# A change to a kernel

A Trainium2 kernel in Tile for eight cores. Each change is traced through the code before it is run; then its result is given, and at the end why.

## The reference

~~~python
import jax, jax.numpy as jnp
from jax import lax
import numpy as np
D_MODEL = 1024
BATCH = 1
SEQ = 512
DEPTH = 1
PLE_DIM = 256
CONV_WIDTH = 1024
CONV_K = 3
N_HEADS = 4
QK_DIM = 1024
V_DIM = 2048
DK = QK_DIM // N_HEADS
DV = V_DIM // N_HEADS
CHUNK = 64
EPS = 1e-6
SPLIT_SIZES = (CONV_WIDTH, CONV_WIDTH, CONV_WIDTH, CONV_WIDTH,
               QK_DIM, QK_DIM, V_DIM, V_DIM, V_DIM, N_HEADS, N_HEADS,
               D_MODEL, D_MODEL)
N_IN = sum(SPLIT_SIZES)
SPLIT_POINTS = tuple(int(s) for s in np.cumsum(SPLIT_SIZES)[:-1])
kernel_name = "hybrid_shortconv_mlstm_gated_merge"
def rmsnorm(x, g):
    xf = x.astype(jnp.float32)
    y = xf * lax.rsqrt(jnp.mean(xf * xf, axis=-1, keepdims=True) + EPS)
    return (y * g.astype(jnp.float32)).astype(x.dtype)
def causal_short_conv(u, w, b):
    s = u.shape[1]
    up = jnp.pad(u, ((0, 0), (CONV_K - 1, 0), (0, 0)))
    y = up[:, 0:s] * w[0]
    for j in range(1, CONV_K):
        y = y + up[:, j:j + s] * w[j]
    return y + b
def mlstm_chunkwise(q, k, v, i_raw, f_raw):
    bsz, s = q.shape[0], q.shape[1]
    nc = s // CHUNK
    f32 = jnp.float32
    def to_chunks(t):
        return t.astype(f32).reshape(bsz, nc, CHUNK, N_HEADS, -1).transpose(1, 0, 3, 2, 4)
    def gate_chunks(t):
        return t.astype(f32).reshape(bsz, nc, CHUNK, N_HEADS).transpose(1, 0, 3, 2)
    qc = to_chunks(q) * (DK ** -0.5)
    kc = to_chunks(k)
    vc = to_chunks(v)
    lic = gate_chunks(i_raw)
    lfc = jax.nn.log_sigmoid(gate_chunks(f_raw))
    mask = jnp.tril(jnp.ones((CHUNK, CHUNK), dtype=bool))
    def step(carry, xs):
        c_st, n_st, m_st = carry
        qq, kk, vv, li, lf = xs
        bcum = jnp.cumsum(lf, axis=-1)
        dmat = bcum[..., :, None] - bcum[..., None, :] + li[..., None, :]
        dmat = jnp.where(mask, dmat, -jnp.inf)
        a = bcum + m_st[..., None]
        m_row = jnp.maximum(a, jnp.max(dmat, axis=-1))
        sc = jnp.einsum('bhld,bhsd->bhls', qq, kk) * jnp.exp(dmat - m_row[..., None])
        inter = jnp.exp(a - m_row)
        num = (jnp.einsum('bhls,bhsv->bhlv', sc, vv)
               + inter[..., None] * jnp.einsum('bhld,bhdv->bhlv', qq, c_st))
        den = jnp.sum(sc, axis=-1) + inter * jnp.einsum('bhld,bhd->bhl', qq, n_st)
        h = num / jnp.maximum(jnp.abs(den), jnp.exp(-m_row))[..., None]
        b_last = bcum[..., -1]
        g = b_last[..., None] - bcum + li
        m_new = jnp.maximum(b_last + m_st, jnp.max(g, axis=-1))
        w = jnp.exp(g - m_new[..., None])
        decay = jnp.exp(b_last + m_st - m_new)
        c_new = decay[..., None, None] * c_st + jnp.einsum('bhsd,bhsv->bhdv', kk * w[..., None], vv)
        n_new = decay[..., None] * n_st + jnp.einsum('bhs,bhsd->bhd', w, kk)
        return (c_new, n_new, m_new), h
    init = (jnp.zeros((bsz, N_HEADS, DK, DV), f32),
            jnp.zeros((bsz, N_HEADS, DK), f32),
            jnp.full((bsz, N_HEADS), -jnp.inf, f32))
    _, hs = lax.scan(step, init, (qc, kc, vc, lic, lfc))
    return hs.transpose(1, 0, 3, 2, 4).reshape(bsz, s, N_HEADS, DV)
def setup_float32(seed: int = 0) -> dict:
    key = jax.random.key(0)
    ks = jax.random.split(key, 16)
    nrm = jax.random.normal
    f32 = jnp.float32
    x = nrm(ks[0], (BATCH, SEQ, D_MODEL), f32)
    p = nrm(ks[1], (DEPTH, BATCH, SEQ, PLE_DIM), f32)
    g_mix = 1.0 + 0.02 * nrm(ks[2], (DEPTH, D_MODEL), f32)
    w_in = nrm(ks[3], (DEPTH, D_MODEL, N_IN), f32) * D_MODEL ** -0.5
    conv_w = nrm(ks[4], (DEPTH, CONV_K, CONV_WIDTH), f32) * CONV_K ** -0.5
    conv_b = 0.02 * nrm(ks[5], (DEPTH, CONV_WIDTH), f32)
    w_a_out = nrm(ks[6], (DEPTH, CONV_WIDTH, D_MODEL), f32) * CONV_WIDTH ** -0.5
    gb_noise = 0.1 * nrm(ks[7], (DEPTH, 2 * N_HEADS), f32)
    f_offset = jnp.concatenate([jnp.zeros((N_HEADS,), f32), jnp.linspace(3.0, 6.0, N_HEADS, dtype=f32)])
    b_gates = gb_noise + f_offset
    g_head = 1.0 + 0.02 * nrm(ks[8], (DEPTH, V_DIM), f32)
    w_b_out = nrm(ks[9], (DEPTH, V_DIM, D_MODEL), f32) * V_DIM ** -0.5
    w_o = nrm(ks[10], (DEPTH, D_MODEL, D_MODEL), f32) * D_MODEL ** -0.5
    g_ple = 1.0 + 0.02 * nrm(ks[11], (DEPTH, D_MODEL), f32)
    w_ple_gate = nrm(ks[12], (DEPTH, D_MODEL, D_MODEL), f32) * D_MODEL ** -0.5
    w_ple = nrm(ks[13], (DEPTH, PLE_DIM, D_MODEL), f32) * PLE_DIM ** -0.5
    g_final = 1.0 + 0.02 * nrm(ks[14], (D_MODEL,), f32)
    return {"x": x, "p": p, "g_mix": g_mix, "w_in": w_in, "conv_w": conv_w,
            "conv_b": conv_b, "w_a_out": w_a_out, "b_gates": b_gates,
            "g_head": g_head, "w_b_out": w_b_out, "w_o": w_o, "g_ple": g_ple,
            "w_ple_gate": w_ple_gate, "w_ple": w_ple, "g_final": g_final}
def reference_float32(x, p, g_mix, w_in, conv_w, conv_b, w_a_out, b_gates, g_head,
              w_b_out, w_o, g_ple, w_ple_gate, w_ple, g_final):
    bsz, s = x.shape[0], x.shape[1]
    for l in range(DEPTH):
        hn = rmsnorm(x, g_mix[l])
        proj = jnp.einsum('bsd,de->bse', hn, w_in[l])
        (xa, ba, ca, za, q, k, v, o, zb, ig, fg, ga, gb) = jnp.split(proj, SPLIT_POINTS, axis=-1)
        ya = ba * causal_short_conv(ca * xa, conv_w[l], conv_b[l])
        ya = jnp.einsum('bsc,cd->bsd', ya * jax.nn.silu(za), w_a_out[l])
        ig = ig + b_gates[l, :N_HEADS]
        fg = fg + b_gates[l, N_HEADS:]
        hb = mlstm_chunkwise(q.reshape(bsz, s, N_HEADS, DK), k.reshape(bsz, s, N_HEADS, DK),
                             v.reshape(bsz, s, N_HEADS, DV), ig, fg)
        hb = rmsnorm(hb, g_head[l].reshape(N_HEADS, DV)).reshape(bsz, s, V_DIM).astype(x.dtype)
        yb = jax.nn.sigmoid(o) * hb * jax.nn.silu(zb)
        yb = jnp.einsum('bsv,vd->bsd', yb, w_b_out[l])
        merged = jax.nn.sigmoid(ga) * ya + jax.nn.sigmoid(gb) * yb
        x = x + jnp.einsum('bsd,de->bse', merged, w_o[l])
        gate = jax.nn.sigmoid(jnp.einsum('bsd,de->bse', rmsnorm(x, g_ple[l]), w_ple_gate[l]))
        x = x + gate * jnp.einsum('bsp,pd->bsd', p[l], w_ple[l])
    return rmsnorm(x, g_final)
_drawn_inputs = setup_float32
def setup_float32(seed=0):
    import zlib
    import numpy as np
    out = dict(_drawn_inputs(seed))
    spreads = {}
    factors = {'g_mix': 4.185,
     'conv_b': 44.696,
     'g_head': 64.0,
     'g_ple': 64.0,
     'g_final': 8.251,
     'p': 8.0,
     'w_ple_gate': 8.0,
     'w_ple': 8.0}
    for name, (base, spread) in spreads.items():
        noise = np.random.default_rng([zlib.crc32(name.encode()), seed]).standard_normal(out[name].shape)
        drawn = base * np.exp(spread * noise) if base else spread * noise
        out[name] = __import__('jax').numpy.asarray(drawn.astype(out[name].dtype))
    for name, factor in factors.items():
        out[name] = (out[name] * factor).astype(out[name].dtype)
    return out
def setup_inputs():
    return {k: jnp.asarray(v).astype(jnp.bfloat16) for k, v in setup_float32(0).items()}
def reference(**inputs):
    out = reference_float32(**{k: v.astype(jnp.float32) for k, v in inputs.items()})
    return jax.tree.map(lambda v: v.astype(jnp.bfloat16), out)
~~~

## The kernel

This version passes the check below.

~~~python
import math
from contextlib import ExitStack
import concourse.bass as bass
from concourse import mybir
from concourse.libnrt import PhysicalAddress, get_dma_mask_from_physical, logical_to_physical_core_id
F32 = mybir.dt.float32
F16 = mybir.dt.float16
BF16 = mybir.dt.bfloat16
ACT = mybir.ActivationFunctionType
OP = mybir.AluOpType
AX = mybir.AxisListType
ALL = ("core_a", "core_b", "hbm")
S, D, KB, TB, TL = 512, 1024, 8, 4, 64
EPS = 1e-6
NF = 11
NWARM = 11
OFF = dict(xa=0, ba=1024, ca=2048, za=3072, q=4096, k=5120, v=6144, o=8192, zb=10240,
           gates=12288, ga=12296, gb=13320)
def peer(arm, r):
    phys = logical_to_physical_core_id(arm.logical - arm.logical % 8 + r, arm.node_id_4, trn_type="TRN2")
    return PhysicalAddress.from_phys(phys), get_dma_mask_from_physical(int(arm) % 128, phys)
def send(cc, sem, arm, r, dst, src):
    pa, mask = peer(arm, r)
    cc.remote_dma(dst, src, remote_sem=sem, pid=pa.pnc, routing_id=pa.rid, dma_engine_mask=mask)
def input_shard_spec():
    return {
        "p": (None, None, ALL, None),
        "conv_w": (None, None, ALL),
        "conv_b": (None, ALL),
        "g_head": (None, ALL),
    }
def kernel(tc, ins, outs):
    nc = tc.nc
    pe, dve, act, pool, sp = nc.tensor, nc.vector, nc.scalar, nc.gpsimd, nc.sync
    ET = mybir.EngineType
    out = outs[0]
    win = ins["w_in"][0].rearrange("(k p) n -> p k n", p=128)
    ALLC = [list(range(8))]
    def after(later, earlier):
        tc.add_manual_dep(later.ins, earlier.ins.name,
                          mybir.DependencyInfo(mybir.DependencyClass.Sync, mybir.DependencyReason.DATA),
                          reason="load order")
    with ExitStack() as st:
        cp = st.enter_context(tc.sbuf_pool(name="const", bufs=1))
        wp = st.enter_context(tc.sbuf_pool(name="wts", bufs=1))
        bp = st.enter_context(tc.sbuf_pool(name="big", bufs=1))
        kp = st.enter_context(tc.sbuf_pool(name="work", bufs=2))
        pp = st.enter_context(tc.psum_pool(name="psum", bufs=8))
        st.enter_context(tc.manual_schedule(engines={ET.PE, ET.SP, ET.DVE, ET.Activation}))
        w1 = ExitStack()
        w1p = w1.enter_context(tc.sbuf_pool(name="w1", bufs=1))
        def psum(shape=(128, 512), dt=F32):
            return pp.tile(list(shape), dt, name="ps", tag="ps")
        def ft(nm, shape=(128, S)):
            return kp.tile(list(shape), F32, name=nm, tag="f", bufs=NF)
        u_snd = bp.tile([128, 8, 2, 2 * TL], BF16, name="u_snd")
        u_rcv = bp.tile([128, 8, 2, 2 * TL], BF16, name="u_rcv")
        yb_snd = bp.tile([128, 4, TL], BF16, name="yb_snd")
        yb_rcv = bp.tile([128, 4, TL], BF16, name="yb_rcv")
        ya_snd = bp.tile([128, 8, TL], BF16, name="ya_snd")
        ya_rcv = bp.tile([128, 8, TL], BF16, name="ya_rcv")
        sg_snd = bp.tile([128, 8, 2, TL], BF16, name="sg_snd")
        sg_rcv = bp.tile([128, 8, 2, TL], BF16, name="sg_rcv")
        st_snd = bp.tile([128, TB], F32, name="st_snd")
        st_rcv = bp.tile([128, 8, TB], F32, name="st_rcv")
        o_snd = bp.tile([TL, D], BF16, name="o_snd")
        qk = bp.tile([128, 2, 2, S], F16, name="qk")
        cst = ExitStack()
        cc = cst.enter_context(tc.collective(replica_groups=ALLC, sems=6,
                                            shared_outs=[qk[:], yb_rcv[:], u_rcv[:], ya_rcv[:], sg_rcv[:], st_rcv[:]]))
        xt = w1p.tile([128, TB, D], BF16, name="xt")
        gmx = cp.tile([8, 128], BF16, name="gmx")
        def load_x(tb):
            sp.dma_start(out=xt[:, tb, :], in_=ins["x"][0, tb * 128:(tb + 1) * 128, :])
        for tb in range(3):
            load_x(tb)
            if tb == 0:
                sp.dma_start(out=gmx[:], in_=ins["g_mix"][0].rearrange("(a b) -> a b", b=128))
        act.preload_act_table_set("natural_log_exp_and_others")
        def index(eng):
            pid = nc.partition_id(engines=[ET.SP, ET.Activation]) if eng is sp else eng.partition_id()
            return pid, (pid >> 1).with_bounds(min_val=0, max_val=3), (pid & 1).with_bounds(min_val=0, max_val=1)
        pid, hd, par = index(sp)
        par_act = par
        wgt = wp.tile([128, KB, D], BF16, name="f_wg")
        xT = wgt[:, 0:4, :].rearrange("p a (b t) -> p (a b) t", t=S).bitcast(F16)
        loads = []
        def chain(ins_, depth):
            if len(loads) >= depth:
                after(ins_, loads[-depth])
            loads.append(ins_)
        wv = w1p.tile([128, KB, 264], BF16, name="wv")
        voff = OFF["v"] + pid * 256
        for k in (slice(0, 4), slice(4, 8)):
            sp.dma_start(out=wv[:, k, 0:256], in_=win[:, k, bass.ds(voff, 256)])
            sp.dma_start(out=wv[:, k, 256:264], in_=win[:, k, OFF["gates"]:OFF["gates"] + 8])
            if k.start == 0:
                load_x(3)
        bgb = cp.tile([128, 8], BF16, name="bgb")
        sp.dma_start(out=bgb[:], in_=ins["b_gates"][0:1, :].to_broadcast([128, 8]))
        def load_w(nm, off, n):
            w = w1p.tile([128, KB, n], BF16, name="w_" + nm)
            chain(sp.dma_start(out=w[:], in_=win[:, :, bass.ds(off, n)]), 4)
            return w
        wqk = load_w("qk", OFF["q"] + par * 1024 + hd * 256, 256)
        wo_ = load_w("o", OFF["o"] + pid * 256, 256)
        wzb = load_w("zb", OFF["zb"] + pid * 256, 256)
        vecs = cp.tile([128, 128], BF16, name="vecs")
        dve.memset(vecs[:], 0.0)
        sp.dma_start(out=vecs[0:8, :], in_=ins["g_ple"][0].rearrange("(a b) -> a b", b=128))
        sp.dma_start(out=vecs[8:11, :], in_=ins["conv_w"][0])
        sp.dma_start(out=vecs[11:12, :], in_=ins["conv_b"][:, :])
        sp.dma_start(out=vecs[12:14, :], in_=ins["g_head"][0].rearrange("(a b) -> a b", b=128))
        sp.dma_start(out=vecs[14:22, :], in_=ins["g_final"][:].rearrange("(a b) -> a b", b=128))
        GPLE, CW, CB, GH, GF = 0, 8, 11, 12, 14
        wcv = {n: load_w(n, OFF[n] + pid * 128, 128) for n in ("xa", "ca", "za", "ba")}
        wgg = load_w("gg", OFF["ga"] + par * 1024 + hd * 256, 256)
        pown = cp.tile([TL, 256], BF16, name="pown")
        sp.dma_start(out=pown[:], in_=ins["p"][0, 0])
        wple = wp.tile([128, 2, D], BF16, name="wple")
        chain(sp.dma_start(out=wple[:], in_=ins["w_ple"][0].rearrange("(k p) n -> p k n", p=128)), 3)
        def load_full(nm, src, kb, w=None):
            if w is None:
                w = wp.tile([128, kb, D], BF16, name="f_" + nm)
            v = src.rearrange("(k p) n -> p k n", p=128)
            for i in range(kb):
                chain(sp.dma_start(out=w[:, i, :], in_=v[:, i, :]), 4)
            return w
        mine, other = par * 512, ((pid + 1) & 1) * 512
        wb = wp.tile([128, 16, 512], BF16, name="f_wb")
        wa = wp.tile([128, 8, D], BF16, name="f_wa")
        wo = wp.tile([128, 8, D], BF16, name="f_wo")
        vb, va, vo = [ins[n][0].rearrange("(k p) n -> p k n", p=128) for n in ("w_b_out", "w_a_out", "w_o")]
        for i in range(0, 16, 2):
            chain(sp.dma_start(out=wb[:, i:i + 2, :], in_=vb[:, i:i + 2, bass.ds(mine, 512)]), 4)
        for h in range(2):
            for i in range(0, 8, 2):
                chain(sp.dma_start(out=wa[:, i:i + 2, h * 512:(h + 1) * 512],
                                   in_=va[:, i:i + 2, bass.ds((mine, other)[h], 512)]), 4)
        for j in range(8):
            row = (mine, other)[j // 4] + (j % 4) * 128
            chain(sp.dma_start(out=wo[:, j, :], in_=ins["w_o"][0][bass.ds(row, 128), :]), 4)
        warm = cp.tile([128, 512], BF16, name="warm")
        dve.memset(warm[:], 0.0)
        nhalf = cp.tile([128, 4], F32, name="nhalf")
        dve.memset(nhalf[:], -0.5)
        def ident(dt, nm):
            t = cp.tile([128, 128], dt, name=nm)
            dve.memset(t[:], 0.0)
            pool.affine_select(out=t[:], in_=t[:], compare_op=OP.not_equal, fill=1.0, base=0,
                               pattern=[[-1, 128]], channel_multiplier=1)
            return t
        idb = ident(BF16, "idb")
        id16 = ident(F16, "id16")
        id32 = ident(F32, "id32")
        mask = cp.tile([128, 128], F32, name="mask")
        dve.memset(mask[:], 0.0)
        pool.affine_select(out=mask[:], in_=mask[:], compare_op=OP.is_ge, fill=-1e30, base=0,
                           pattern=[[1, 128]], channel_multiplier=-1)
        tri = cp.tile([128, 128], BF16, name="tri")
        dve.memset(tri[:], 1.0)
        pool.affine_select(out=tri[:], in_=tri[:], compare_op=OP.is_ge, fill=0.0, base=0,
                           pattern=[[1, 128]], channel_multiplier=-1)
        ones32 = cp.tile([128, 512], F32, name="ones32")
        dve.memset(ones32[:], 1.0)
        onesb = cp.tile([128, 128], BF16, name="onesb")
        dve.memset(onesb[:], 1.0)
        epsc = cp.tile([128, 1], F32, name="epsc")
        dve.memset(epsc[:], EPS)
        ups = kp.tile([128, S + 2], F32, name="ups", bufs=1)
        dve.memset(ups[:, 0:2], 0.0)
        _, hd_dve, par_dve = index(dve)
        wps = psum()
        def warmup(n):
            for i in range(n):
                pe.matmul(wps[:], lhsT=warm[:, 0:128], rhs=warm[:], start=True, stop=True)
        warmup(5)
        gmp = psum((128, 8), BF16)
        pe.transpose(gmp[:], gmx[:], idb[0:8, 0:8])
        gmT = cp.tile([128, 8], F32, name="gmT")
        ss = kp.tile([128, TB], F32, name="ss", bufs=1)
        rr = kp.tile([128, TB], F32, name="rr", bufs=1)
        hT = bp.tile([128, KB, S], F16, name="hT")
        rb = kp.tile([128, S], F16, name="rb", bufs=1)
        vsb = bp.tile([128, TB, 256], F16, name="vsb")
        gr = kp.tile([128, TB, 8], F32, name="gr", bufs=1)
        r16 = kp.tile([128, TB], F16, name="r16", bufs=1)
        def sumsq(tb):
            junk = kp.tile([128, D], BF16, name="junk", tag="f", bufs=NF)
            act.activation(junk[:], xt[:, tb, :], ACT.Square, accum_out=ss[:, tb:tb + 1])
        def norm_r(tb):
            dve.tensor_scalar(rr[:, tb:tb + 1], ss[:, tb:tb + 1], 1.0 / D, EPS, op0=OP.mult, op1=OP.add)
            pool.tensor_tensor(rr[:, tb:tb + 1], rr[:, tb:tb + 1], nhalf[:, 0:1], op=OP.pow)
        def tr(tb, h):
            ps = psum((128, 4, 128))
            for k in range(4):
                kb = h * 4 + k
                pe.matmul(ps[:, k, :], lhsT=xt[:, tb, kb * 128:(kb + 1) * 128], rhs=idb[:],
                          start=True, stop=True)
            return ps
        def evac(tb, h, ps, eng):
            if eng is dve:
                dve.tensor_tensor(xT[:, h * 4:h * 4 + 4, tb * 128:(tb + 1) * 128], ps[:],
                                  gmT[:, h * 4:h * 4 + 4].unsqueeze(2).to_broadcast([128, 4, 128]), op=OP.mult)
            else:
                for k in range(4):
                    act.activation(xT[:, h * 4 + k, tb * 128:(tb + 1) * 128], ps[:, k, :], ACT.Copy,
                                   scale=gmT[:, h * 4 + k:h * 4 + k + 1])
        def vproj(tb, ps, k0, k1):
            for kb in range(k0, k1):
                pe.matmul(ps[:], lhsT=xT[:, kb, tb * 128:(tb + 1) * 128], rhs=wv[:, kb, :],
                          start=kb == 0, stop=kb == KB - 1)
        def gevac(tb, ps):
            dve.scalar_tensor_tensor(out=gr[:, tb, :], in0=ps[:, 256:264], scalar=rr[:, tb:tb + 1], in1=bgb[:],
                                     op0=OP.mult, op1=OP.add)
        def vevac(tb, ps):
            act.activation(vsb[:, tb, :], ps[:, 0:256], ACT.Copy, scale=rr[:, tb:tb + 1])
        il = kp.tile([128, 2, TB], F32, name="il", bufs=1)
        fr = kp.tile([128, TB], F32, name="fr", bufs=1)
        fa = kp.tile([128, TB], F32, name="fa", bufs=1)
        def gate_a():
            dve.tensor_copy(fr[:], gr[:, :, bass.ds(hd_dve + 4, 1)].squeeze(2))
            dve.tensor_copy(il[:, 0, :], gr[:, :, bass.ds(hd_dve, 1)].squeeze(2))
            act.activation(fa[:], fr[:], ACT.Abs)
            act.activation(fa[:], fa[:], ACT.Exp, scale=-1.0)
            act.activation(fa[:], fa[:], ACT.Ln, bias=1.0)
        def rrow(tb):
            pe.matmul(rbp[:, tb * 128:(tb + 1) * 128], lhsT=r16[:, tb:tb + 1].to_broadcast([128, 128]), rhs=id16[:],
                      start=True, stop=True)
        def scale_h(kb, eng=dve):
            eng.tensor_tensor(hT[:, kb, :], xT[:, kb, :], rb[:], op=OP.mult)
        for tb in range(TB):
            sumsq(tb)
        dve.tensor_copy(gmT[:], gmp[:])
        t0 = tr(0, 0), tr(0, 1)
        evac(0, 0, t0[0], dve)
        evac(0, 1, t0[1], dve)
        pe.matmul(wps[:, 0:256], lhsT=warm[:, 0:128], rhs=warm[:, 0:256], start=True, stop=True)
        t1 = tr(1, 0), tr(1, 1)
        norm_r(0)
        evac(1, 0, t1[0], dve)
        evac(1, 1, t1[1], dve)
        t2 = tr(2, 0), tr(2, 1)
        norm_r(1)
        evac(2, 0, t2[0], dve)
        v = [psum((128, 264)) for _ in range(2)]
        vproj(0, v[0], 0, 4)
        vproj(1, v[1], 0, 4)
        t3 = tr(3, 0), tr(3, 1)
        norm_r(2)
        evac(2, 1, t2[1], dve)
        evac(3, 1, t3[1], act)
        v += [psum((128, 264)) for _ in range(2)]
        rbp = psum()
        vproj(2, v[2], 0, 4)
        norm_r(3)
        evac(3, 0, t3[0], dve)
        dve.tensor_copy(r16[:], rr[:])
        vproj(0, v[0], 4, 8)
        vproj(1, v[1], 4, 8)
        vproj(2, v[2], 4, 8)
        for tb in range(TB):
            rrow(tb)
        act.copy(rb[:, 0:256], rbp[:, 0:256])
        act.copy(rb[:, 256:], rbp[:, 256:])
        for kb in (6, 7):
            scale_h(kb, pool)
        gevac(0, v[0])
        vevac(0, v[0])
        gevac(1, v[1])
        vevac(1, v[1])
        vproj(3, v[3], 0, 8)
        scale_h(0)
        gevac(2, v[2])
        vevac(2, v[2])
        gevac(3, v[3])
        gate_a()
        vevac(3, v[3])
        scale_h(1)
        scale_h(2)
        def split(col, nm):
            t = kp.tile([128, 2, TB], BF16, name=nm, bufs=1)
            dve.tensor_copy(t[:, 0, :], col)
            dve.tensor_tensor(t[:, 1, :], col, t[:, 0, :], op=OP.subtract)
            return t
        def rows(ps, t):
            for tb in range(TB):
                n = t.shape[1]
                for i in range(n):
                    pe.matmul(ps[:, tb * 128:(tb + 1) * 128], lhsT=t[:, i, tb:tb + 1].to_broadcast([128, 128]),
                              rhs=idb[:], start=i == 0, stop=i == n - 1)
        def proj(w, j=0, also={}, src=hT):
            ps = psum()
            for kb in range(KB):
                if kb in also:
                    also[kb]()
                pe.matmul(ps[:], lhsT=w[:, kb, j * 128:(j + 1) * 128], rhs=src[:, kb, :],
                          start=kb == 0, stop=kb == KB - 1)
            return ps
        dve.scalar_tensor_tensor(out=il[:, 1, :], in0=fr[:], scalar=0.0, in1=fa[:],
                                 op0=OP.min, op1=OP.subtract)
        lf2 = split(il[:, 1, :], "lf2")
        def gate_cols():
            for i in range(2):
                pe.matmul(fps[:], lhsT=tri[:], rhs=lf2[:, i, :], start=i == 0, stop=False, skip_group_check=True)
            for n in range(1, TB):
                for i in range(2):
                    pe.matmul(fps[:, n:], lhsT=onesb[:], rhs=lf2[:, i, 0:TB - n], start=False,
                              stop=n == TB - 1 and i == 1, skip_group_check=True)
        fps = psum((128, TB))
        Fcol = kp.tile([128, TB], F32, name="Fcol", bufs=1)
        g = kp.tile([128, TB], F32, name="g", bufs=1)
        gc = kp.tile([128, TB], F32, name="gc", bufs=1)
        gps = psum()
        scale_h(3)
        ps = proj(wqk, 0, src=xT)
        gate_cols()
        scale_h(4)
        dve.tensor_copy(Fcol[:], fps[:])
        dve.tensor_tensor(g[:], il[:, 0, :], Fcol[:], op=OP.subtract)
        g2 = split(g[:], "g2")
        dve.tensor_scalar(gc[:], g[:], -math.log(16.0), None, op0=OP.add)
        scale_h(5)
        dve.tensor_tensor(qk[:, bass.ds(par_dve, 1), 0, :].squeeze(1), ps[:], rb[:], op=OP.mult)
        ps = proj(wqk, 1, also={5: lambda: rows(gps, g2)})
        act.copy(qk[:, bass.ds(par_act, 1), 1, :].squeeze(1), ps[:])
        wg = load_full("wg", ins["w_ple_gate"][0], 8, wgt)
        M = ft("M")
        dve.tensor_tensor_scan(M[:], ones32[:], gps[:], -3.0e38, op0=OP.mult, op1=OP.max)
        nM = ft("nM", (128, TB, 128))
        dve.tensor_tensor(nM[:], mask[:].unsqueeze(1).to_broadcast([128, TB, 128]),
                          M[:].rearrange("p (a b) -> p a b", b=128), op=OP.subtract)
        for arm in tc.SwitchCoreId([ET.Pool], n=128):
            me = arm.logical % 8
            send(cc, cc.sems[4], arm, me ^ 1, qk[:, me & 1], qk[:, me & 1])
            cc.wait_inc(cc.sems[4], bin(peer(arm, me ^ 1)[1]).count("1"), acquire=[qk[:]])
        qT, kT = qk[:, 0], qk[:, 1]
        xown = bp.tile([128, D], BF16, name="xown")
        dve.tensor_copy(xown[:], xt[:, bass.ds(hd_dve, 1), :].squeeze(1))
        xsel = cp.tile([128, TL], BF16, name="xsel")
        dve.tensor_copy(xsel[:], idb[:, bass.ds(par_dve * TL, TL)])
        W = []
        for j in range(TB):
            w = ft("W%d" % j, (128, S - 128 * j))
            act.activation(w[:, 0:128], nM[:, j, :], ACT.Exp, bias=gc[:, j:j + 1])
            if j < TB - 1:
                act.activation(w[:, 128:], M[:, (j + 1) * 128:], ACT.Exp, bias=gc[:, j:j + 1], scale=-1.0)
            W.append(w)
        Mcol = kp.tile([128, TB], F32, name="Mcol", bufs=1)
        for j in range(TB):
            jk = kp.tile([128, 128], F32, name="jk")
            dve.scalar_tensor_tensor(out=jk[:], in0=M[:, j * 128:(j + 1) * 128], scalar=1.0, in1=id32[:],
                                     op0=OP.mult, op1=OP.mult, accum_out=Mcol[:, j:j + 1])
        dve.tensor_tensor(Mcol[:], Mcol[:], Fcol[:], op=OP.add)
        em = kp.tile([128, TB], F32, name="em", bufs=1)
        act.activation(em[:], Mcol[:], ACT.Exp, scale=-1.0)
        vps = psum((128, 128), BF16)
        pe.transpose(vps[:], vecs[:], idb[:])
        vec = cp.tile([128, 26], F32, name="vec")
        dve.tensor_copy(vec[:], vps[:, 0:26])
        gh4 = cp.tile([128, 2], F32, name="gh4")
        dve.tensor_scalar(gh4[:], vec[:, GH:GH + 2], 0.25, None, op0=OP.mult)
        to, tz, Bn = [None] * 2, [None] * 2, [None] * 2
        def gate_o(b, also={}):
            ps = proj(wo_, b, also=also)
            to[b] = ft("to")
            act.activation(to[b][:], ps[:], ACT.Tanh, scale=0.5)
        def gate_z(b, ps):
            tz[b] = ft("tz")
            act.activation(tz[b][:], ps[:], ACT.Tanh, scale=0.5)
        def gate_m(b, ps):
            dve.scalar_tensor_tensor(out=to[b][:], in0=to[b][:], scalar=1.0, in1=ps[:], op0=OP.add, op1=OP.mult)
            dve.scalar_tensor_tensor(out=tz[b][:], in0=tz[b][:], scalar=1.0, in1=to[b][:], op0=OP.add, op1=OP.mult)
        def gate_n(b):
            Bn[b] = ft("Bn")
            dve.scalar_tensor_tensor(out=Bn[b][:], in0=nps[b][:], scalar=gh4[:, b:b + 1], in1=tz[b][:],
                                     op0=OP.mult, op1=OP.mult)
        gate_o(0)
        pz = proj(wzb, 0)
        gate_z(0, pz)
        P = []
        def scores():
            for j in range(TB):
                n = S - 128 * j
                sps = psum((128, n))
                for d in range(2):
                    pe.matmul(sps[:], lhsT=kT[:, d, j * 128:(j + 1) * 128], rhs=qT[:, d, j * 128:],
                              start=d == 0, stop=d == 1)
                pj = kp.tile([128, n], BF16, name="P%d" % j, bufs=1)
                dve.tensor_tensor(pj[:], sps[:], W[j][:], op=OP.mult)
                P.append(pj)
            gate_m(0, pz)
        gate_o(1, {2: scores})
        nps = [psum(), psum()]
        sqs = []
        for b in range(2):
            for j in range(TB):
                pe.matmul(nps[b][:, j * 128:], lhsT=vsb[:, j, b * 128:(b + 1) * 128], rhs=P[j][:],
                          start=j == 0, stop=j == TB - 1)
            sq = kp.tile([128, S], BF16, name="sq")
            act.activation(sq[:], nps[b][:], ACT.Square, scale=512.0 ** -0.5)
            sqs.append(sq)
        sqt = kp.tile([128, S], BF16, name="sqt", bufs=1)
        dps = psum((128, 2, TB))
        Pt = kp.tile([128, 384], BF16, name="Pt", bufs=1)
        pool.tensor_tensor(Pt[:], P[0][:, 128:], P[1][:], op=OP.add)
        pool.tensor_tensor(Pt[:, 128:], Pt[:, 128:], P[2][:], op=OP.add)
        pool.tensor_tensor(Pt[:, 256:], Pt[:, 256:], P[3][:], op=OP.add)
        for tb in range(TB):
            pe.matmul(dps[:, 0, tb:tb + 1], lhsT=Pt[:, (tb - 1) * 128:tb * 128] if tb else P[0][:, 0:128],
                      rhs=onesb[:, 0:1], start=True, stop=True)
        da = kp.tile([128, TB], F32, name="da", bufs=1)
        act.activation(da[:], dps[:, 0, :], ACT.Abs)
        dve.tensor_tensor(da[:], da[:], em[:], op=OP.max)
        dm2 = kp.tile([128, TB], F32, name="dm2", bufs=1)
        dve.scalar_tensor_tensor(out=dm2[:], in0=da[:], scalar=0.5 * EPS, in1=da[:], op0=OP.mult, op1=OP.mult)
        pool.tensor_tensor(sqt[:], sqs[0][:], sqs[1][:], op=OP.add)
        gate_n(0)
        qps = psum((128, TB))
        def ssq():
            for tb in range(TB):
                pe.matmul(qps[:, tb:tb + 1], lhsT=sqt[:, tb * 128:(tb + 1) * 128], rhs=onesb[:, 0:1],
                          start=True, stop=True)
        pz = proj(wzb, 1)
        gate_z(1, pz)
        ps = proj(wcv["xa"], also={0: ssq})
        dve.tensor_tensor(st_snd[:], qps[:], dm2[:], op=OP.add)
        inc = cc.remote_dma_broadcast_einops(st_rcv[:], st_snd[:], remote_sem=cc.sems[0], repeat="R p c -> S p R c")
        cc.wait_inc(cc.sems[0], inc, acquire=[st_rcv[:]])
        gate_m(1, pz)
        gate_n(1)
        xa = ft("xa")
        act.copy(xa[:], ps[:])
        ps = proj(wcv["ca"])
        rh = kp.tile([128, TB], F32, name="rh", bufs=1)
        h2 = (hd_dve * 2).with_bounds(min_val=0, max_val=6)
        h3 = (hd_dve * 2 + 1).with_bounds(min_val=1, max_val=7)
        dve.tensor_tensor(rh[:], st_rcv[:, bass.ds(h2, 1), :].squeeze(1), st_rcv[:, bass.ds(h3, 1), :].squeeze(1),
                          op=OP.add)
        rhc = kp.tile([128, 1, TB], BF16, name="rhc", bufs=1)
        pool.tensor_tensor(rhc[:, 0, :], rh[:], nhalf[:], op=OP.pow)
        dve.tensor_tensor(ups[:, 2:], ps[:], xa[:], op=OP.mult)
        rps = psum()
        pza = proj(wcv["za"], also={3: lambda: rows(rps, rhc)})
        rhb = ft("rhb")
        act.copy(rhb[:], rps[:])
        yc = ft("yc")
        act.activation(yc[:], ups[:, 0:S], ACT.Identity, scale=vec[:, CW:CW + 1], bias=vec[:, CB:CB + 1])
        for b in range(2):
            us = u_snd[:].rearrange("p (s a) b t -> p a s b t", a=2)
            dve.tensor_tensor(us[:, 0, :, b, :], Bn[b][:].rearrange("p (s t) -> p s t", t=2 * TL),
                              rhb[:].rearrange("p (s t) -> p s t", t=2 * TL), op=OP.mult)
            act.copy(us[:, 1, :, b, :], us[:, 0, :, b, :])
        inc = cc.remote_dma_broadcast_einops(u_rcv[:], u_snd[:], remote_sem=cc.sems[1],
                                             rearrange="R p S b t -> S p R b t")
        cc.wait_inc(cc.sems[1], inc, acquire=[u_rcv[:]])
        for j in (1, 2):
            dve.scalar_tensor_tensor(out=yc[:], in0=ups[:, j:j + S], scalar=vec[:, CW + j:CW + j + 1],
                                     in1=yc[:], op0=OP.mult, op1=OP.add)
        tza = ft("tza")
        act.activation(tza[:], pza[:], ACT.Tanh, scale=0.5)
        dve.scalar_tensor_tensor(out=tza[:], in0=tza[:], scalar=1.0, in1=pza[:], op0=OP.add, op1=OP.mult)
        dve.scalar_tensor_tensor(out=tza[:], in0=tza[:], scalar=0.5, in1=yc[:], op0=OP.mult, op1=OP.mult)
        ps = proj(wcv["ba"])
        dve.tensor_tensor(ya_snd[:].rearrange("p s t -> p (s t)"), tza[:], ps[:], op=OP.mult)
        inc = cc.remote_dma_broadcast_einops(ya_rcv[:], ya_snd[:], remote_sem=cc.sems[2],
                                             rearrange="R p S t -> S p R t")
        cc.wait_inc(cc.sems[2], inc, acquire=[ya_rcv[:]])
        ptp = psum((128, 2, TL), BF16)
        for j in range(2):
            pe.transpose(ptp[:, j, :], pown[:, j * 128:(j + 1) * 128], idb[0:TL, 0:TL])
        pT = kp.tile([128, 2, TL], BF16, name="pT", bufs=1)
        dve.tensor_copy(pT[:], ptp[:])
        for j in range(2):
            ps = proj(wgg, j)
            tg = ft("tg")
            act.activation(tg[:], ps[:], ACT.Tanh, scale=0.5)
            dve.tensor_scalar(sg_snd[:, :, j, :], tg[:].rearrange("p (s t) -> p s t", t=TL), 0.5, 0.5,
                              op0=OP.mult, op1=OP.add)
        inc = cc.remote_dma_broadcast_einops(sg_rcv[:], sg_snd[:], remote_sem=cc.sems[3],
                                             rearrange="R p S j t -> S p R j t")
        cc.wait_inc(cc.sems[3], inc, acquire=[sg_rcv[:]])
        sgv = sg_rcv[:].rearrange("p (h g) j t -> p g h j t", g=2)
        dgf = cp.tile([128, KB, 128], BF16, name="dgf")
        for m in range(KB):
            dve.tensor_scalar(dgf[:, m, :], idb[:], vec[:, GF + m:GF + m + 1], None, op0=OP.mult)
        H = 4
        plp = psum((128, KB, TL))
        for m in range(KB):
            for j in range(2):
                pe.matmul(plp[:, m, :], lhsT=wple[:, j, m * 128:(m + 1) * 128], rhs=pT[:, j, :],
                          start=j == 0, stop=j == 1)
        plh = kp.tile([128, KB, TL], BF16, name="plh", bufs=1)
        act.activation(plh[:], plp[:], ACT.Copy, scale=0.5)
        act.preload_act_table_set("natural_log_exp_and_others")
        far_act = (((par_act + 1) & 1) * TL).with_bounds(min_val=0, max_val=TL)
        near = (par_dve * TL).with_bounds(min_val=0, max_val=TL)
        own2 = (par_dve * 2).with_bounds(min_val=0, max_val=2)
        far2 = (((par_dve + 1) & 1) * 2).with_bounds(min_val=0, max_val=2)
        m2 = [kp.tile([128, 4, TL], (F32, BF16)[h], name="m2%d" % h, bufs=1) for h in range(2)]
        for i in range(2):
            ps = psum((128, 2, 2 * TL))
            for j in range(2):
                for r in range(16):
                    pe.matmul(ps[:, j, :], lhsT=wb[:, r, (2 * i + j) * 128:(2 * i + j + 1) * 128],
                              rhs=u_rcv[:, r // 2, r % 2, :], start=r == 0, stop=r == 15)
            act.copy(yb_snd[:, 2 * i:2 * i + 2, :], ps[:, :, bass.ds(far_act, TL)])
            own = (par_dve * 2 + i).with_bounds(min_val=i, max_val=2 + i)
            dve.tensor_tensor(m2[0][:, 2 * i:2 * i + 2, :], ps[:, :, bass.ds(near, TL)],
                              sgv[:, 1, bass.ds(own, 1)].squeeze(1), op=OP.mult)
        for arm in tc.SwitchCoreId([ET.Pool], n=128):
            me = arm.logical % 8
            send(cc, cc.sems[5], arm, me ^ 1, yb_rcv[:], yb_snd[:])
            cc.wait_inc(cc.sems[5], bin(peer(arm, me ^ 1)[1]).count("1"), acquire=[yb_rcv[:]])
        cst.close()
        w1.close()
        op_ = st.enter_context(tc.sbuf_pool(name="o", bufs=1, reuse_waits="tile"))
        o_rcv = [[op_.tile([TL, 4, 512], BF16, name="o_rcv%d%d" % (h, c)) for c in range(2)] for h in range(2)]
        o_all = [o[:] for oh in o_rcv for o in oh]
        c2 = st.enter_context(tc.collective(replica_groups=ALLC, sems=4, shared_outs=o_all))
        mg = [kp.tile([128, H, TL], BF16, name="mg%d" % h, bufs=1) for h in range(2)]
        for h in range(2):
            ps = psum((128, H, TL))
            for m in range(H):
                for r in range(8):
                    pe.matmul(ps[:, m, :], lhsT=wa[:, r, (h * H + m) * 128:(h * H + m + 1) * 128],
                              rhs=ya_rcv[:, r, :], start=r == 0, stop=r == 7)
            half = bass.ds((own2, far2)[h], 2)
            m1 = kp.tile([128, H, TL], (F32, BF16)[h], name="m1%d" % h, bufs=1)
            dve.tensor_tensor(m1[:].rearrange("p (a j) t -> p a j t", j=2),
                              ps[:].rearrange("p (a j) t -> p a j t", j=2), sgv[:, 0, half], op=OP.mult)
            if h == 1:
                dve.tensor_tensor(m2[1][:].rearrange("p (a j) t -> p a j t", j=2),
                                  yb_rcv[:].rearrange("p (a j) t -> p a j t", j=2), sgv[:, 1, half], op=OP.mult)
            dve.tensor_tensor(mg[h][:], m1[:], m2[h][:], op=OP.add)
        PIECES = [(0, 2), (2, 4), (4, 8)]
        x1t = [psum((128, b - a, TL)) for a, b in PIECES]
        def x1p(m):
            i = min(m // 2, 2)
            return x1t[i][:, m - PIECES[i][0], :]
        for m in range(KB):
            pe.matmul(x1p(m), lhsT=xown[:, m * 128:(m + 1) * 128], rhs=xsel[:], start=m in (0, 2, 4), stop=False,
                      skip_group_check=True)
        for h in range(2):
            for m in range(KB):
                for r in range(H):
                    pe.matmul(x1p(m), lhsT=wo[:, h * H + r, m * 128:(m + 1) * 128], rhs=mg[h][:, r, :],
                              start=False, stop=h == 1 and r == H - 1, skip_group_check=True)
        xg = kp.tile([128, KB, TL], BF16, name="xg", bufs=1)
        sq1 = kp.tile([128, KB, TL], BF16, name="sq1", bufs=1)
        xpl = [kp.tile([128, 4, TL], (F32, BF16)[h], name="xpl%d" % h, bufs=1) for h in range(2)]
        zp = [psum((128, 2, TL)) for _ in range(4)]
        r1b = psum((128, TL))
        r1s = kp.tile([128, TL], F32, name="r1s", bufs=1)
        def scale_x(i):
            a, b = PIECES[i]
            dve.tensor_tensor(xg[:, a:b, :], x1t[i][:], vec[:, GPLE + a:GPLE + b].unsqueeze(2)
                              .to_broadcast([128, b - a, TL]), op=OP.mult)
        def sq_x(i):
            a, b = PIECES[i]
            act.activation(sq1[:, a:b, :], x1t[i][:], ACT.Square)
        def add_p(i):
            a, b = PIECES[i]
            dve.tensor_tensor(xpl[a // 4][:, a % 4:a % 4 + b - a, :], x1t[i][:], plh[:, a:b, :], op=OP.add)
        def zmm(m, h):
            for r in range(H):
                pe.matmul(zp[m // 2][:, m % 2, :], lhsT=wg[:, h * H + r, m * 128:(m + 1) * 128],
                          rhs=xg[:, h * H + r, :], start=h == 0 and m % 2 == 0 and r == 0,
                          stop=h == 1 and r == H - 1, skip_group_check=True)
        scale_x(0)
        sq_x(0)
        scale_x(1)
        sq_x(1)
        sq_x(2)
        scale_x(2)
        for m in range(3):
            zmm(m, 0)
        for m in range(KB):
            if m == H:
                zmm(3, 0)
            pe.matmul(r1b[:], lhsT=onesb[:], rhs=sq1[:, m, :], start=m == 0, stop=m == KB - 1)
        act.activation(r1s[:], r1b[:], ACT.Ln, scale=1.0 / D, bias=epsc[:])
        act.activation(r1s[:], r1s[:], ACT.Exp, scale=-0.5)
        act.preload_act_table_set("exp_and_others")
        for i in range(3):
            add_p(i)
        for m in range(4, 8):
            zmm(m, 0)
        for m in range(KB):
            zmm(m, 1)
        def two(nm, dt):
            return [kp.tile([128, 4, TL], dt, name=nm + str(h), bufs=1) for h in range(2)]
        zr, zt, zw, x2s, sq2s = two("zr", F32), two("zt", F16), two("zw", BF16), two("x2", BF16), two("sq2", BF16)
        def part(t, i):
            return t[i // 2][:, (i % 2) * 2:(i % 2) * 2 + 2, :]
        for i in range(4):
            dve.tensor_tensor(part(zr, i), zp[i][:], r1s[:].unsqueeze(1).to_broadcast([128, 2, TL]), op=OP.mult)
        for h in range(2):
            act.activation(zt[h][:], zr[h][:], ACT.Tanh, scale=0.5)
        act.preload_act_table_set("natural_log_exp_and_others")
        for h in range(2):
            dve.tensor_tensor(zw[h][:], zt[h][:], plh[:, 4 * h:4 * h + 4, :], op=OP.mult)
        for i in range(2):
            pool.tensor_tensor(part(x2s, i), part(zw, i), part(xpl, i), op=OP.add)
        dve.tensor_tensor(x2s[1][:], zw[1][:], xpl[1][:], op=OP.add)
        dve.tensor_tensor(part(sq2s, 0), part(x2s, 0), part(x2s, 0), op=OP.mult)
        dve.tensor_tensor(sq2s[1][:], x2s[1][:], x2s[1][:], op=OP.mult)
        dve.tensor_tensor(part(sq2s, 1), part(x2s, 1), part(x2s, 1), op=OP.mult)
        otp = [psum((TL, 256)) for _ in range(4)]
        r2c = psum((TL, 1))
        def tr_o(i):
            for j in range(2):
                pe.matmul(otp[i][:, j * 128:(j + 1) * 128], lhsT=part(x2s, i)[:, j, :], rhs=dgf[:, 2 * i + j, :],
                          start=True, stop=True)
        def ssq2(i):
            for j in range(2):
                pe.matmul(r2c[:], lhsT=part(sq2s, i)[:, j, :], rhs=onesb[:, 0:1], start=i == 0 and j == 0,
                          stop=i == 1 and j == 1)
        tr_o(0)
        tr_o(2)
        tr_o(3)
        for i in (0, 2, 3, 1):
            ssq2(i)
        tr_o(1)
        r2 = kp.tile([TL, 1], F32, name="r2", bufs=1)
        act.activation(r2[:], r2c[:], ACT.Ln, scale=1.0 / D, bias=epsc[0:TL, :])
        act.activation(r2[:], r2[:], ACT.Exp, scale=-0.5)
        for c in range(2):
            dve.tensor_scalar(o_snd[:, c * 512:c * 512 + 256], otp[2 * c][:], r2[:], None, op0=OP.mult)
            act.activation(o_snd[:, c * 512 + 256:c * 512 + 512], otp[2 * c + 1][:], ACT.Copy, scale=r2[:])
        for arm in tc.SwitchCoreId([ET.Pool], n=128):
            me = arm.logical % 8
            if me > 0:
                for c in range(2):
                    send(c2, c2.sems[me // 4 * 2 + c], arm, 0, o_rcv[me // 4][c][:, me % 4],
                         o_snd[:, c * 512:(c + 1) * 512])
            if me == 0:
                c2.wait_entry_barrier(synchronizes=o_all)
                for h in range(2):
                    n = 0
                    for r in range(max(4 * h, 1), 4 * h + 4):
                        n += bin(get_dma_mask_from_physical(
                            logical_to_physical_core_id(arm.logical + r, arm.node_id_4, trn_type="TRN2"),
                            int(arm) % 128)).count("1")
                    for c in range(2):
                        c2.wait_inc(c2.sems[2 * h + c], n, acquire=[o_rcv[h][c][:]])
        def store(eng, h, c):
            eng.dma_start(out=out[0, 256 * h:256 * h + 256, c * 512:(c + 1) * 512].rearrange(
                "(r p) f -> p r f", p=TL)[:, 1 - h:], in_=o_rcv[h][c][:, 1 - h:])
        with tc.If(pid == 0):
            sp.dma_start(out=out[0, 0:TL], in_=o_snd[:])
            for h in range(2):
                for c in range(2):
                    store((sp, act)[h], h, c)
~~~

## The check

Each version is built for the chip and then run in the instruction-level simulator with its race detector on. The run must end, and the outputs must be finite and agree with the reference within bounds. A version can fail by a data race, a semaphore race, a deadlock, NaN or inf, wrong values, a read of memory that it has not written, or a refusal by the build. The simulator fills memory that was never written with NaN and refuses most reads of bytes that still belong to an earlier tile. Tile gives a tile its slot at its first write; tiles of one tag take their slots in the order in which the code first writes them, while other ready work may be reordered; a deadlock over slots is found when the kernel is built.

## Change 1, to the kernel above

~~~diff
--- before.py
+++ after.py
@@ -490,8 +490,8 @@
             for j in range(2):
                 pe.matmul(plp[:, m, :], lhsT=wple[:, j, m * 128:(m + 1) * 128], rhs=pT[:, j, :],
                           start=j == 0, stop=j == 1)
-        plh = kp.tile([128, KB, TL], BF16, name="plh", bufs=1)
-        act.activation(plh[:], plp[:], ACT.Copy, scale=0.5)
+        ple = kp.tile([128, KB, TL], BF16, name="ple", bufs=1)
+        act.copy(ple[:], plp[:])
         act.preload_act_table_set("natural_log_exp_and_others")
         far_act = (((par_act + 1) & 1) * TL).with_bounds(min_val=0, max_val=TL)
         near = (par_dve * TL).with_bounds(min_val=0, max_val=TL)
@@ -548,7 +548,7 @@
                               start=False, stop=h == 1 and r == H - 1, skip_group_check=True)
         xg = kp.tile([128, KB, TL], BF16, name="xg", bufs=1)
         sq1 = kp.tile([128, KB, TL], BF16, name="sq1", bufs=1)
-        xpl = [kp.tile([128, 4, TL], (F32, BF16)[h], name="xpl%d" % h, bufs=1) for h in range(2)]
+        x1s = [kp.tile([128, 4, TL], (F32, BF16)[h], name="x1s%d" % h, bufs=1) for h in range(2)]
         zp = [psum((128, 2, TL)) for _ in range(4)]
         r1b = psum((128, TL))
         r1s = kp.tile([128, TL], F32, name="r1s", bufs=1)
@@ -559,9 +559,9 @@
         def sq_x(i):
             a, b = PIECES[i]
             act.activation(sq1[:, a:b, :], x1t[i][:], ACT.Square)
-        def add_p(i):
+        def keep_x(i):
             a, b = PIECES[i]
-            dve.tensor_tensor(xpl[a // 4][:, a % 4:a % 4 + b - a, :], x1t[i][:], plh[:, a:b, :], op=OP.add)
+            dve.tensor_copy(x1s[a // 4][:, a % 4:a % 4 + b - a, :], x1t[i][:])
         def zmm(m, h):
             for r in range(H):
                 pe.matmul(zp[m // 2][:, m % 2, :], lhsT=wg[:, h * H + r, m * 128:(m + 1) * 128],
@@ -581,30 +581,30 @@
             pe.matmul(r1b[:], lhsT=onesb[:], rhs=sq1[:, m, :], start=m == 0, stop=m == KB - 1)
         act.activation(r1s[:], r1b[:], ACT.Ln, scale=1.0 / D, bias=epsc[:])
         act.activation(r1s[:], r1s[:], ACT.Exp, scale=-0.5)
-        act.preload_act_table_set("exp_and_others")
         for i in range(3):
-            add_p(i)
+            keep_x(i)
         for m in range(4, 8):
             zmm(m, 0)
         for m in range(KB):
             zmm(m, 1)
         def two(nm, dt):
             return [kp.tile([128, 4, TL], dt, name=nm + str(h), bufs=1) for h in range(2)]
-        zr, zt, zw, x2s, sq2s = two("zr", F32), two("zt", F16), two("zw", BF16), two("x2", BF16), two("sq2", BF16)
+        zr, ze, zs, zw = two("zr", F32), two("ze", F32), two("zs", BF16), two("zw", BF16)
+        x2s, sq2s = two("x2", BF16), two("sq2", BF16)
         def part(t, i):
             return t[i // 2][:, (i % 2) * 2:(i % 2) * 2 + 2, :]
         for i in range(4):
             dve.tensor_tensor(part(zr, i), zp[i][:], r1s[:].unsqueeze(1).to_broadcast([128, 2, TL]), op=OP.mult)
         for h in range(2):
-            act.activation(zt[h][:], zr[h][:], ACT.Tanh, scale=0.5)
-        act.preload_act_table_set("natural_log_exp_and_others")
+            act.activation(ze[h][:], zr[h][:], ACT.Exp, scale=-1.0)
         for h in range(2):
-            dve.tensor_tensor(zw[h][:], zt[h][:], plh[:, 4 * h:4 * h + 4, :], op=OP.mult)
-        for i in range(2):
-            pool.tensor_tensor(part(x2s, i), part(zw, i), part(xpl, i), op=OP.add)
-        dve.tensor_tensor(x2s[1][:], zw[1][:], xpl[1][:], op=OP.add)
-        dve.tensor_tensor(part(sq2s, 0), part(x2s, 0), part(x2s, 0), op=OP.mult)
-        dve.tensor_tensor(sq2s[1][:], x2s[1][:], x2s[1][:], op=OP.mult)
+            dve.tensor_scalar(zs[h][:], ze[h][:], 1.0, -1.0, op0=OP.add, op1=OP.pow)
+            dve.tensor_tensor(zw[h][:], zs[h][:], ple[:, 4 * h:4 * h + 4, :], op=OP.mult)
+        pool.tensor_tensor(part(x2s, 0), part(zw, 0), part(x1s, 0), op=OP.add)
+        dve.tensor_tensor(x2s[1][:], zw[1][:], x1s[1][:], op=OP.add)
+        dve.tensor_tensor(part(x2s, 1), part(zw, 1), part(x1s, 1), op=OP.add)
+        act.activation(part(sq2s, 0), part(x2s, 0), ACT.Square)
+        act.activation(sq2s[1][:], x2s[1][:], ACT.Square)
         dve.tensor_tensor(part(sq2s, 1), part(x2s, 1), part(x2s, 1), op=OP.mult)
         otp = [psum((TL, 256)) for _ in range(4)]
         r2c = psum((TL, 1))
~~~

### Trace

1. The hunks, in the order of the diff.
 - `plh` (0.5·psum) becomes `ple`, a plain `act.copy(ple[:], plp[:])`: [128, 8, 64] BF16, same pool and size.
 - `xpl` becomes `x1s`: two halves, F32 and BF16, [128, 4, 64], same size.
 - `add_p` becomes `keep_x`: a DVE copy out of `x1t[i]` without the add of `plh`.
 - The preload of `exp_and_others` goes, `add_p(i)` becomes `keep_x(i)`, and the later preload of `natural_log_exp_and_others` goes.
 - `zt` (F16) is replaced by `ze` (F32) and `zs` (BF16). Tanh becomes `Exp` with `scale=-1.0`, followed by `dve.tensor_scalar(... 1.0, -1.0, op0=OP.add, op1=OP.pow)` and a multiply by `ple`.
 - The adds for `x2s` are one on pool and two on DVE. Two squares move to ACT. No semaphore or collective changes.

2. Algebra. The old form was x1 + 0.5·p + tanh(z/2)·0.5·p. Since sigmoid(z) = 0.5 + 0.5·tanh(z/2), this equals x1 + sigmoid(z)·p. The new form is zs = (1 + exp(-z))^-1, zw = zs·ple and x2 = x1s + zw. With `ple` unscaled this is the same quantity. Is a half left anywhere? `plh` has no reader left: the old ones were `add_p` and the `zw` multiply, and both are rewritten. The formula matches the reference.

3. Writers and readers of the new names.
 - `ple` is written whole from `plp`, before the gate block, and read as `ple[:, 4 * h:4 * h + 4, :]`, which gives blocks 0..3 and 4..7.
 - `keep_x(0)` writes `x1s[0]` blocks 0..1 and `keep_x(1)` writes blocks 2..3. `keep_x(2)` has a=4, b=8, so it writes `x1s[1]` blocks 0..3. All are covered before `x2s` reads them.
 - `ze[h]`, `zs[h]` and `zw[h]` are each written whole before being read.
 - `part(x2s, 0)` and `part(x2s, 1)` fill `x2s[0]`; `x2s[1]` is written whole. `sq2s` gets parts 0 and 1 and `[1]`.
 No unwritten read is found.

4. Engine legality. `pool.tensor_tensor(part(x2s, 0), part(zw, 0), part(x1s, 0), op=OP.add)` has only SBUF operands, so pool's lack of a PSUM path does not matter. `keep_x` reads one PSUM operand on DVE and writes SBUF. The Trainium skill (PSUM page) permits this, its limit being one PSUM tensor input. The ACT squares read and write SBUF. The `add` then `pow` pair has two immediates on a DVE `tensor_scalar`. Printed uses of `OP.pow` are on pool, and the Trainium skill does not say that DVE lacks it, so legality stays slightly open.

5. Activation tables. `natural_log_exp_and_others` is preloaded after `ple`. Ln and Exp for `r1s` follow, then the new Exp, the squares, and Ln and Exp for `r2`. The removed switch served Tanh, and no Tanh remains after that point. A Square already runs in `sq_x` under the same set. The removed preloads carried no wait another line needs.

6. Queue order and PSUM slots. DVE runs the `zr` products, then zs[0], zw[0], zs[1], zw[1], x2s[1], x2s part 1 and the sq2s part 1 square. ACT's two squares wait on x2s part 0 (pool) and x2s[1] (DVE). Neither producer waits on ACT beyond `ze`. PE's `tr_o(0)`, `tr_o(2)` and `tr_o(3)` wait on these too, so no cycle arises.
 In PSUM, three `x1t`, four `zp` and `r1b` fill all eight slots. The four `otp` and `r2c` then need freed ones. The last readers of `x1t` are `keep_x(0..2)`, issued on DVE before `zr`, so release does not depend on later work.

7. Space. `zt` had 2 × 512 B; `ze` takes 2 × 1024 B and `zs` adds 2 × 512 B, so growth is 2048 B per partition. An estimate of the pools is: wts 69632, big about 33900, const about 8500, w1 about 37000, work about 49200. That is about 198 KB, against about 212992 usable bytes. Adding 2048 B leaves ample room, and the `o` pool (16384 B) opens after `w1` closes. No refusal for space.

8. Range of the new exponential: can exp(-z) leave fp32? The inputs set the scale. `g_ple` is near 1 times 64, and `w_ple_gate` is normal times 1024^-0.5 times 8. The normalised x has mean square 1. So z, summed over 1024 terms, has standard deviation about 64 · 8 = 512.
 The kernel forms z in full: `xg` multiplies `x1t` by `vec[:, GPLE + a:GPLE + b]`, `zmm` multiplies by `wg`, and `zr` multiplies by `r1s`. Nothing clamps it before
 `act.activation(ze[h][:], zr[h][:], ACT.Exp, scale=-1.0)`.
 fp32 exp overflows above about 88.7. The condition z < -88.7 is z below -0.17 standard deviations, about 43 % of the elements. A typical case is z = -500, whose exp(500) is about 10^217. The output `ze` is F32, whose top is 3.4·10^38, so the stored value is inf. This occurs at h=0 already, on every core.

9. Does the inf reach the output? `inf + 1` is inf, and `pow(inf, -1)` is 0. Then `zw` is 0 · ple, with ple finite, so x2 = x1. This is also what saturated sigmoid gives. The final output would then be finite and correct. For positive z, exp underflows to 0 and zs is 1. So wrong values do not follow; what remains is an inf in `ze` on the way. Tanh in the earlier code is bounded by 1, and that code keeps its masks at `-1e30` and its scan start at `-3.0e38`, all finite.

10. Could the engine clamp instead? The Trainium skill's page on ScalarE activation tables describes a high-saturation cubic beyond the threshold, and its ScalarE page notes that exp overflows far positive. Neither promises a finite clamp for exp. The plain reading is inf at fp32 overflow. Precision otherwise: `zs` in BF16 carries the relative error of one rounding, as `zw` already did, and closes.

11. Weighing. Ordering, coverage, space and algebra all close. The fault met first is the overflow in `ze[0]`, certain for the given inputs because z has a spread near 512. The doubt is whether an intermediate inf that later becomes 0 counts against the kernel; if not, the version would pass. `pow` on DVE is a lesser doubt. The forecast is an inf on the way, at the first Exp of -z.

Verdict before the run: it produces NaN or inf (chance of passing: 17 in 100).

### Result

The version produced NaN or inf.

~~~text
concourse.bass_interp.WorkerFailure: Worker process crashed during simulation: 1 (exit code 1), 2 (exit code 1), 3 (exit code 1), 4 (exit code 1), 5 (exit code 1), 6 (exit code 1), 7 (exit code 1), 8 (exit code 1)
Worker 1 raised bass_rust.NonfiniteError: dt.float32@zr0_1565_set:[[256, 128], [1, 256]]_acted has 13993 nonfinite elements, 42.7032470703125%
(The other workers' errors are in this exception's `raised`, and on stderr.)
~~~

## Trying a fix

Step 8 found this fault: the message's `zr0_1565_set`, 128 by 256, is `zr[0]` passed through the first Exp, and 13993 of 32768 elements, 42.70 %, matches its 43 %. A floor on `zr` keeps `ze` finite for both halves.

~~~diff
--- before.py
+++ after.py
@@ -597,4 +597,5 @@
             dve.tensor_tensor(part(zr, i), zp[i][:], r1s[:].unsqueeze(1).to_broadcast([128, 2, TL]), op=OP.mult)
         for h in range(2):
+            dve.tensor_scalar(zr[h][:], zr[h][:], -80.0, None, op0=OP.max)
             act.activation(ze[h][:], zr[h][:], ACT.Exp, scale=-1.0)
         for h in range(2):
~~~

With z at least -80 the largest `ze` is exp(80), about 5.5e34, finite in F32; its inverse, about 1.8e-35, is normal in BF16 and negligible after the product with `ple`. Large positive z still gives 1. The clamp is in place, with no new tile or slot, and DVE waits on nothing later. The remaining risk is `pow` on DVE or a later value that the first stop hid. Chance of passing: 88 in 100.

The patched version stopped with an error in the simulator.

~~~text
concourse.bass_interp.WorkerFailure: Worker process crashed during simulation: 1 (exit code 1), 2 (exit code 1), 3 (exit code 1), 4 (exit code 1), 7 (exit code 1), 8 (exit code 1)
Worker 1 raised NotImplementedError: DVE TensorScalarPtr wait:S[Activation_88]>=50 out=[dt.bfloat16@zs0_1569_set:[[256, 128], [1, 256]]] in=[dt.float32@ze0_1567_set:[[256, 128], [1, 256]], 1, -1] op0=AluOpType.add reverse0=False op1=AluOpType.pow reverse1=False apply_transpose=False is_tensor_scalar_addr=False is_scalar_tensor_tensor=False is_tensor_tensor_scan=False negate_second_output=False  update:S[DVE_88]++1 layer=timed_kernel: pow has no VectorE implementation on trn2 (neuron-cc rejects it); use GpSimd
(The other workers' errors are in this exception's `raised`, and on stderr.)
~~~

### A second try, on top of the first

The first fault is gone: `zs0_1569_set` is made after the Exp whose operand was nonfinite, so the clamp on `zr` held and a second fault shows. The message names the DVE instruction that reads `ze0_1567_set` with the immediates 1 and -1, op0 add and op1 pow. That is change 1's line `dve.tensor_scalar(zs[h][:], ze[h][:], 1.0, -1.0, op0=OP.add, op1=OP.pow)`, and trn2's VectorE has no pow. Step 5's table and the algebra are not involved. A repair has to supply 1/(1 + ze) without that operation: an add in `ze`, then VectorE's reciprocal, the form that the Trainium skill's ScalarE page recommends. This keeps the sigmoid on the same engine and in the same order. The other printed uses, in `norm_r` and for `rhc`, already run on `pool`.

~~~diff
--- before.py
+++ after.py
@@ -590,5 +590,5 @@
         def two(nm, dt):
             return [kp.tile([128, 4, TL], dt, name=nm + str(h), bufs=1) for h in range(2)]
-        zr, ze, zs, zw = two("zr", F32), two("ze", F32), two("zs", BF16), two("zw", BF16)
+        zr, ze, zs, zw = two("zr", F32), two("ze", F32), two("zs", F32), two("zw", BF16)
         x2s, sq2s = two("x2", BF16), two("sq2", BF16)
         def part(t, i):
@@ -600,5 +600,6 @@
             act.activation(ze[h][:], zr[h][:], ACT.Exp, scale=-1.0)
         for h in range(2):
-            dve.tensor_scalar(zs[h][:], ze[h][:], 1.0, -1.0, op0=OP.add, op1=OP.pow)
+            dve.tensor_scalar(ze[h][:], ze[h][:], 1.0, None, op0=OP.add)
+            dve.reciprocal(zs[h][:], ze[h][:])
             dve.tensor_tensor(zw[h][:], zs[h][:], ple[:, 4 * h:4 * h + 4, :], op=OP.mult)
         pool.tensor_tensor(part(x2s, 0), part(zw, 0), part(x1s, 0), op=OP.add)
~~~

No pow is left on DVE. `ze` lies between 1 and about 5.5e34, so its reciprocal is finite and nonzero. `zs` in F32 avoids an early rounding and adds 1024 bytes per partition, within the room that step 7 counted. Both operations stay in DVE order, so no new cycle of waits arises. What remains is an accuracy bound or a fault in the final stages that neither run reached. Chance of passing: 88 in 100.

The patched version passed the check.

The patched version passed, so clamp and reciprocal together cure both faults; it was not run on a chip. It keeps the exponential form and gives up the one-instruction `add` and `pow`, with two more DVE instructions per half, and BF16 for `zs`, whose F32 form no run tested as needed. The second cause says the Exp's "operand was nonfinite": `zr` was finite, near 512 in spread, and the result overflowed.

## Why change 1 failed

Two rules decide the case. The checker refuses a nonfinite result even where the next operation would turn it to 0, as the first message shows. VectorE has no pow on trn2, and the compiler rejects it, as the second message states; that fault showed only once the overflow was gone.

Before the change, Tanh, bounded by 1, stood between `zr` and the product, and both `OP.pow` instructions ran on `pool`.

By IEEE rules the inf would have ended as the saturated sigmoid, 0 (not run). For the overflow, nothing here shows harm on a chip, so the clamp may do no more than quiet the check. The pow is different, since the compiler rejects it.

The trace in hindsight. Step 8 decided the first result and holds. Step 10's plain reading, inf and not a finite clamp, is confirmed for the simulator. The doubt in step 11, whether an inf that later becomes 0 counts, is settled: it does. Step 11's other half, that the version would pass if the inf did not count, is false: the DVE `pow` would still have stopped the run. Step 4's open point, DVE `pow`, was the second fault: the build let it through and the simulator refused it, so reaching simulation had not closed that doubt. Step 6 on slots and step 7 on space hold: the patched version passed, with 1024 bytes more for `zs`. Step 9's claim that the output stays finite behind an inf was not run. The passing run keeps the preloads of change 1 removed, which bears out step 5 on waits.

To carry over. When a sigmoid by Tanh is rewritten as 1/(1 + exp(-z)), work out the spread of z from the input scales and compare it with 88.7, since this checker refuses an intermediate inf even where the next operation would turn it to 0; and check that the engine has the operation that takes the inverse, because VectorE on trn2 has no pow and a build that succeeds does not show that it has.
